# Re-pacing of the fill matmuls and of the per-step order on the tensor, scalar and vector engines in the differential-attention loop

A Trainium2 kernel in raw Bass, reviewed for correctness before it was run.

## The reference

~~~python
import math
import jax, jax.numpy as jnp
from jax import lax
import numpy as np
D_MODEL = 1024
BATCH = 1
SEQ = 512
DEPTH = 1
CHUNK = 64
Q_BLOCK = 128
N_HEADS = 8
HEAD_DIM = 64
ATTN_WIDTH = N_HEADS * 2 * HEAD_DIM
POOL_WINDOWS = (2, 4, 8, 16)
POOL_GROUP = 128
N_POOL_GROUPS = len(POOL_WINDOWS)
POOL_WIDTH = N_POOL_GROUPS * POOL_GROUP
IN_WIDTH = 3 * ATTN_WIDTH + POOL_WIDTH
N_BRANCHES = 2
N_BUCKETS = 32
MAX_DISTANCE = 128
MEM_LEN = 256
X_HEADS = 4
X_HEAD_DIM = D_MODEL // X_HEADS
N_EXPERTS = 32
TOP_K = 4
D_FF = D_MODEL
SWIGLU_ALPHA = 1.702
SWIGLU_LIMIT = 7.0
MOE_BLOCK = 128
EPS = 1e-6
kernel_name = "hybrid_diffattn_pool_moe_chunk_causal"
def rms_norm(x, g):
    xf = x.astype(jnp.float32)
    y = xf * lax.rsqrt(jnp.mean(xf * xf, axis=-1, keepdims=True) + EPS)
    return (y * g.astype(jnp.float32)).astype(x.dtype)
def t5_bucket(rel):
    nb = N_BUCKETS // 2
    ret = (rel > 0).astype(jnp.int32) * nb
    n = jnp.abs(rel)
    max_exact = nb // 2
    nf = jnp.maximum(n, 1).astype(jnp.float32)
    large = max_exact + (jnp.log(nf / max_exact) / math.log(MAX_DISTANCE / max_exact)
                         * (nb - max_exact)).astype(jnp.int32)
    large = jnp.minimum(large, nb - 1)
    return ret + jnp.where(n < max_exact, n, large)
def diff_attention(q, k, v, lam, rel_bias):
    S = q.shape[1]
    scale = HEAD_DIM ** -0.5
    pos = jnp.arange(S, dtype=jnp.int32)
    table = rel_bias.astype(jnp.float32)
    outs = []
    for start in range(0, S, Q_BLOCK):
        end = start + Q_BLOCK
        qb = q[:, start:end]
        kb = k[:, :end]
        vb = v[:, :end]
        qpos = pos[start:end]
        kpos = pos[:end]
        logits = jnp.einsum('bqhmd,bkhmd->bmhqk', qb, kb).astype(jnp.float32) * scale
        bias = jnp.transpose(table[t5_bucket(kpos[None, :] - qpos[:, None])], (2, 0, 1))
        allowed = (kpos[None, :] // CHUNK) <= (qpos[:, None] // CHUNK)
        logits = jnp.where(allowed, logits + bias, -jnp.inf)
        p = jax.nn.softmax(logits, axis=-1)
        w = p[:, 0] - lam * p[:, 1]
        outs.append(jnp.einsum('bhqk,bkhd->bqhd', w.astype(v.dtype), vb))
    return jnp.concatenate(outs, axis=1)
def multiscale_pool(u):
    S = u.shape[1]
    uf = u.astype(jnp.float32)
    cs = jnp.pad(jnp.cumsum(uf, axis=1), ((0, 0), (1, 0), (0, 0)))
    t = jnp.arange(1, S + 1, dtype=jnp.float32)
    outs = []
    for g, w in enumerate(POOL_WINDOWS):
        sl = slice(g * POOL_GROUP, (g + 1) * POOL_GROUP)
        c = cs[..., sl]
        upper = c[:, 1:]
        lower = jnp.pad(c[:, :S + 1 - w], ((0, 0), (w - 1, 0), (0, 0)))
        mean = (upper - lower) / jnp.minimum(t, float(w))[None, :, None]
        outs.append(mean - uf[..., sl])
    return jnp.stack(outs, axis=2).astype(u.dtype)
def memory_cross_attention(h, m, w_q, w_kv, w_o):
    B, S, D = h.shape
    M = m.shape[1]
    q = (h @ w_q).reshape(B, S, X_HEADS, X_HEAD_DIM)
    kv = (m @ w_kv).reshape(B, M, 2, X_HEADS, X_HEAD_DIM)
    logits = jnp.einsum('bshd,bmhd->bhsm', q, kv[:, :, 0]).astype(jnp.float32) * (X_HEAD_DIM ** -0.5)
    p = jax.nn.softmax(logits, axis=-1)
    o = jnp.einsum('bhsm,bmhd->bshd', p.astype(h.dtype), kv[:, :, 1]).reshape(B, S, D)
    return o @ w_o
def moe_ffn(h, w_router, b_router, w_gu, b_gu, w_down, b_down):
    B, S, D = h.shape
    N = B * S
    hf = h.reshape(N, D)
    logits = (hf @ w_router).astype(jnp.float32) + b_router.astype(jnp.float32)
    top_val, top_idx = lax.top_k(logits, TOP_K)
    gates = jax.nn.softmax(top_val, axis=-1)
    expert = top_idx.reshape(-1).astype(jnp.int32)
    token = jnp.repeat(jnp.arange(N, dtype=jnp.int32), TOP_K)
    gate = gates.reshape(-1)
    counts = jnp.bincount(expert, length=N_EXPERTS)
    padded = (counts + MOE_BLOCK - 1) // MOE_BLOCK * MOE_BLOCK
    start = jnp.cumsum(counts) - counts
    pend = jnp.cumsum(padded)
    pstart = pend - padded
    order = jnp.argsort(expert)
    e_sorted = expert[order]
    rank = jnp.arange(N * TOP_K, dtype=jnp.int32) - start[e_sorted]
    dest = pstart[e_sorted] + rank
    R = N * TOP_K + N_EXPERTS * MOE_BLOCK
    row_token = jnp.zeros((R,), jnp.int32).at[dest].set(token[order])
    row_gate = jnp.zeros((R,), jnp.float32).at[dest].set(gate[order])
    n_blocks = R // MOE_BLOCK
    block_start = jnp.arange(n_blocks, dtype=pend.dtype) * MOE_BLOCK
    block_expert = jnp.minimum(jnp.searchsorted(pend, block_start, side='right'), N_EXPERTS - 1)
    xs = hf[row_token].reshape(n_blocks, MOE_BLOCK, D)
    def expert_block(args):
        xb, e = args
        gu = xb @ w_gu[e] + b_gu[e]
        x_glu = jnp.minimum(gu[:, :D_FF], SWIGLU_LIMIT)
        x_lin = jnp.clip(gu[:, D_FF:], -SWIGLU_LIMIT, SWIGLU_LIMIT)
        act = x_glu * jax.nn.sigmoid(SWIGLU_ALPHA * x_glu) * (x_lin + 1)
        return act @ w_down[e] + b_down[e]
    ys = lax.map(expert_block, (xs, block_expert)).reshape(R, D)
    out = jax.ops.segment_sum(ys * row_gate[:, None].astype(ys.dtype), row_token, num_segments=N)
    return out.reshape(B, S, D)
def setup_inputs(seed: int = 0) -> dict:
    key = jax.random.key(seed)
    ks = iter(jax.random.split(key, 40))
    L = DEPTH
    f32 = jnp.float32
    def nrm(shape, scale):
        return jax.random.normal(next(ks), shape, f32) * scale
    def gain(shape):
        return 1.0 + nrm(shape, 0.05)
    return {
        "x": nrm((BATCH, SEQ, D_MODEL), 1.0),
        "mem": nrm((BATCH, MEM_LEN, D_MODEL), 1.0),
        "norm_mix_g": gain((L, D_MODEL)),
        "w_in": nrm((L, D_MODEL, IN_WIDTH), D_MODEL ** -0.5),
        "lambda_q1": nrm((L, HEAD_DIM), 0.1),
        "lambda_k1": nrm((L, HEAD_DIM), 0.1),
        "lambda_q2": nrm((L, HEAD_DIM), 0.1),
        "lambda_k2": nrm((L, HEAD_DIM), 0.1),
        "rel_bias": nrm((N_BUCKETS, N_HEADS), 0.5),
        "subln_g": gain((L, 2 * HEAD_DIM)),
        "w_attn_up": nrm((L, ATTN_WIDTH, D_MODEL), ATTN_WIDTH ** -0.5),
        "pool_mix": nrm((L, N_POOL_GROUPS, POOL_GROUP, POOL_GROUP), POOL_GROUP ** -0.5),
        "pool_scale": 1.0 + nrm((L, POOL_WIDTH), 0.1),
        "w_pool_up": nrm((L, POOL_WIDTH, D_MODEL), POOL_WIDTH ** -0.5),
        "w_gate": nrm((L, D_MODEL, N_BRANCHES * D_MODEL), D_MODEL ** -0.5),
        "b_gate": nrm((L, N_BRANCHES * D_MODEL), 0.1),
        "w_out": nrm((L, D_MODEL, D_MODEL), D_MODEL ** -0.5),
        "norm_x_g": gain((L, D_MODEL)),
        "norm_mem_g": gain((L, D_MODEL)),
        "w_xq": nrm((L, D_MODEL, D_MODEL), D_MODEL ** -0.5),
        "w_xkv": nrm((L, D_MODEL, 2 * D_MODEL), D_MODEL ** -0.5),
        "w_xo": nrm((L, D_MODEL, D_MODEL), D_MODEL ** -0.5),
        "norm_ffn_g": gain((L, D_MODEL)),
        "w_router": nrm((L, D_MODEL, N_EXPERTS), D_MODEL ** -0.5),
        "b_router": nrm((L, N_EXPERTS), 0.01),
        "w_gu": nrm((L, N_EXPERTS, D_MODEL, 2 * D_FF), D_MODEL ** -0.5),
        "b_gu": nrm((L, N_EXPERTS, 2 * D_FF), 0.01),
        "w_down": nrm((L, N_EXPERTS, D_FF, D_MODEL), D_FF ** -0.5),
        "b_down": nrm((L, N_EXPERTS, D_MODEL), 0.01),
        "final_norm_g": gain((D_MODEL,)),
    }
def reference(x, mem, norm_mix_g, w_in, lambda_q1, lambda_k1, lambda_q2, lambda_k2, rel_bias,
              subln_g, w_attn_up, pool_mix, pool_scale, w_pool_up, w_gate, b_gate, w_out,
              norm_x_g, norm_mem_g, w_xq, w_xkv, w_xo, norm_ffn_g, w_router, b_router,
              w_gu, b_gu, w_down, b_down, final_norm_g):
    B, S, D = x.shape
    for l in range(DEPTH):
        h = rms_norm(x, norm_mix_g[l])
        proj = h @ w_in[l]
        q = proj[..., :ATTN_WIDTH].reshape(B, S, N_HEADS, 2, HEAD_DIM)
        k = proj[..., ATTN_WIDTH:2 * ATTN_WIDTH].reshape(B, S, N_HEADS, 2, HEAD_DIM)
        v = proj[..., 2 * ATTN_WIDTH:3 * ATTN_WIDTH].reshape(B, S, N_HEADS, 2 * HEAD_DIM)
        u = proj[..., 3 * ATTN_WIDTH:]
        lam_init = 0.8 - 0.6 * math.exp(-0.3 * l)
        lam = (jnp.exp(jnp.sum(lambda_q1[l].astype(jnp.float32) * lambda_k1[l].astype(jnp.float32)))
               - jnp.exp(jnp.sum(lambda_q2[l].astype(jnp.float32) * lambda_k2[l].astype(jnp.float32)))
               + lam_init)
        a = diff_attention(q, k, v, lam, rel_bias)
        a = rms_norm(a, subln_g[l]) * (1.0 - lam_init)
        y_a = a.reshape(B, S, ATTN_WIDTH) @ w_attn_up[l]
        pooled = multiscale_pool(u)
        mixed = jnp.einsum('bsgc,gcd->bsgd', pooled, pool_mix[l]).reshape(B, S, POOL_WIDTH)
        y_b = (mixed * pool_scale[l]) @ w_pool_up[l]
        g = jax.nn.sigmoid(h @ w_gate[l] + b_gate[l]).reshape(B, S, N_BRANCHES, D)
        merged = g[:, :, 0] * y_a + g[:, :, 1] * y_b
        x = x + merged @ w_out[l]
        hx = rms_norm(x, norm_x_g[l])
        m = rms_norm(mem, norm_mem_g[l])
        x = x + memory_cross_attention(hx, m, w_xq[l], w_xkv[l], w_xo[l])
        hf = rms_norm(x, norm_ffn_g[l])
        x = x + moe_ffn(hf, w_router[l], b_router[l], w_gu[l], b_gu[l], w_down[l], b_down[l])
    return rms_norm(x, final_norm_g)
_drawn_inputs = setup_inputs
def setup_inputs(seed=0):
    import zlib
    import numpy as np
    out = dict(_drawn_inputs(seed))
    spreads = {}
    factors = {'norm_x_g': 4.396, 'b_gu': 8.0, 'b_down': 8.0}
    for name, (base, spread) in spreads.items():
        noise = np.random.default_rng([zlib.crc32(name.encode()), seed]).standard_normal(out[name].shape)
        drawn = base * np.exp(spread * noise) if base else spread * noise
        out[name] = __import__('jax').numpy.asarray(drawn.astype(out[name].dtype))
    for name, factor in factors.items():
        out[name] = (out[name] * factor).astype(out[name].dtype)
    return out
~~~

## The kernel before

This version passed the check below.

Parts that the change does not touch are left out, as marked.

~~~python
import math
from contextlib import ExitStack
import concourse.bass as bass
from concourse import mybir
from concourse.alu_op_type import AluOpType as ALU
F32 = mybir.dt.float32
F32R = mybir.dt.float32r
BF16 = mybir.dt.bfloat16
I32 = mybir.dt.int32
U32 = mybir.dt.uint32
ACT = mybir.ActivationFunctionType
AX = mybir.AxisListType
P = 128
D = 1024
KT = D // P
T = 512
TT = T // P
HEADS = 8
HD = 64
WINDOWS = (2, 4, 8, 16)
PAD = 16
CHUNK = 64
MEM = 256
XH = 4
E = 32
TOPK = 4
CAP = 96
EXTRA = T * TOPK // CAP
BLOCKS = E + EXTRA + 1
EPS = 1e-6
LAM_INIT = 0.8 - 0.6 * math.exp(0.0)
RELW = 640
NEG = -1e30
LIMIT = 7.0
ALPHA = 1.702
RING = 4
RAWS = 6
FIRST = 3
QTS = (0, 3, 1, 2)
UW = 2048
KB = 1024
SB0 = 16512
GROUPS = [("u", 1, 2, "dve"), ("q", 1, 2, "act"), ("k", 1, 2, "act"), ("v", 1, 2, "act"),
# ... lines 44 to 49 left out
class Chunk:
    def __init__(self, name, c, index, first_unit, units, emptier, order):
        self.name, self.c, self.index = name, c, index
        self.first_unit, self.units = first_unit, units
        self.end_unit = first_unit + units
        self.emptier = emptier
        self.emptied = order + 1
        self.bank = 4 * (index % 2)
def plan_chunks():
    chunks, unit, emptied = [], 0, {"act": 0, "dve": 0, "fill": 0}
    for name, n, units, emptier in GROUPS:
        for _ in range(n):
            c = sum(ch.name == name for ch in chunks)
            chunks.append(Chunk(name, c, len(chunks), unit, units, emptier, emptied[emptier]))
            unit += units
            emptied[emptier] += 1
    return chunks, unit
CHUNKS, DENSE_UNITS = plan_chunks()
assert DENSE_UNITS % RING == 0
OF = {name: [c for c in CHUNKS if c.name == name] for name, *_ in GROUPS}
FILL = OF["q"][1:] + OF["k"][1:] + OF["v"][1:] + OF["g0"]
TILE_MMS = 3 * KT
CHUNK_MMS = 4 * TILE_MMS
STEPS = HEADS * TT
def filled(it):
    if it >= STEPS + 2:
        return CHUNK_MMS * len(FILL)
    return min(17 * max(min(it + 1, 17), 0) + 9 * max(it - 16, 0), CHUNK_MMS * len(FILL))
def unit_filled(u):
    n = u - FILL[0].first_unit
    return CHUNK_MMS * (n // 2) + (3 * TILE_MMS + TILE_MMS // 2 if n % 2 == 0 else CHUNK_MMS)
VEC_ROWS = (("norm_mix_g", 8), ("norm_x_g", 8), ("norm_mem_g", 8), ("norm_ffn_g", 8), ("b_gate", 16),
            ("pool_scale", 4), ("subln_g", 1))
def bucket(rel):
    n = abs(rel)
    large = min(8 + sum(n * n >= 64 * 2 ** j for j in range(1, 9)), 15)
    return (16 if rel > 0 else 0) + (n if n < 8 else large)
def bucket_runs():
    runs = []
    for c in range(RELW):
        b = bucket(c - (T - 1))
        if runs and runs[-1][0] == b:
            runs[-1][2] = c + 1
        else:
            runs.append([b, c, c + 1])
    return runs
BUCKET_RUNS = bucket_runs()
def vec_column(name):
    at = 0
    for n, rows in VEC_ROWS:
        if n == name:
            return at
        at += rows
    raise KeyError(name)
def build(nc, A, out):
    with ExitStack() as ctx:
# ... lines 106 to 116 left out
        def sem(name):
            return ctx.enter_context(nc.semaphore(name))
# ... lines 119 to 142 left out
        X = at("X", 160, [P, TT, D])
# ... lines 144 to 256 left out
        ps = ctx.enter_context(nc.psum_tensor("ps", [P, 8, 512], F32))
        hf_rows = nc.dram_tensor("hf_rows", [T + CAP, D], F32, kind="Internal").ap()
        slot_table = nc.dram_tensor("slot_table", [CAP * BLOCKS, 2], I32, kind="Internal").ap()
        moe_rows = nc.dram_tensor("moe_rows", [T + CAP, D], F32, kind="Internal").ap()
        bias_rows = nc.dram_tensor("bias_rows", [HEADS, P, RELW], F32, kind="Internal").ap()
# ... lines 262 to 313 left out
        NORM_X, NORM_MEM, NORM_HX, NORM_FFN, NORM_OUT = range(5)
        SQ_BEFORE = {NORM_X: 0, NORM_MEM: TT, NORM_HX: TT + 2, NORM_FFN: 2 * TT + 2}
        W = {"q": (A["w_in"][0], 0), "k": (A["w_in"][0], D), "v": (A["w_in"][0], 2 * D), "u": (A["w_in"][0], 3 * D),
# ... lines 317 to 319 left out
        UNITS = [(ch, h) for ch in CHUNKS for h in range(ch.units)]
        MAIN, TAIL = DENSE_UNITS - 4, DENSE_UNITS
# ... lines 322 to 327 left out
        def _(sp):
            for t in range(TT):
                sp.dma_start(x_raw[:, t, :], A["x"][0, t * P:(t + 1) * P, :]).then_inc(x_in[t], 16)
            sp.wait_ge(vecs_in, 16 * len(VEC_ROWS))
            def dense_unit(u):
                ch, half = UNITS[u]
# ... lines 334 to 383 left out
        def _(pool):
# ... lines 385 to 403 left out
            for b, c0, c1 in BUCKET_RUNS:
                g.tensor_copy(biasrep[:, :, c0:c1], relrow[:, b, :].unsqueeze(2).broadcast_to([P, HEADS, c1 - c0])
                              ).then_inc(biasrep_ready, 1)
            pool.wait_ge(biasrep_ready, len(BUCKET_RUNS))
            pool.dma_start(bias_rows.rearrange("h p c -> p h c"), biasrep[:, :, :]).then_inc(biasrep_out, 16)
            pool.wait_ge(biasrep_out, 16)
# ... lines 410 to 422 left out
            for st in range(STEPS):
                pool.wait_ge(exp_ready, 2 * st + 2)
                g.tensor_scalar(aeps[:, st:st + 1], att[:, st % 8, 4:5], att[:, st % 8, 4:5], 2 * HD * EPS, ALU.mult,
                                ALU.mult).then_inc(aeps_ready, 1)
# ... lines 427 to 431 left out
                g.tensor_tensor(ascale[:, st:st + 1], aeps[:, st:st + 1], mhalf[:, :], ALU.pow
                                ).then_inc(ascale_ready, 1)
                h = (st + 3) // TT + 1
                if st % TT == 1 and h < HEADS:
                    pool.wait_ge(z_ready, 2 * TT * (h - 1))
                    load_bias(h)
                if st % TT == 3 and h < HEADS:
                    mask_bias(h)
            pool.wait_ge(av_ps, STEPS)
            g.memset(zeros[:, :], 0.0).then_inc(zeros_ready, 1)
            pool.wait_ge(mix_lo, 4)
            pool.wait_ge(mix_hi, 4)
            for t in range(MEM // P):
                pool.dma_start(mem_raw[:, t, :], A["mem"][0, t * P:(t + 1) * P, :]).then_inc(mem_in, 16)
            pool.wait_ge(unit_used, OF["xv"][-1].end_unit)
            pool.dma_start(X[:, :, :], A["x"][0].rearrange("(t p) d -> p t d", p=P)).then_inc(x_again, 16)
            pool.wait_ge(turned, 3 * KT)
# ... lines 449 to 565 left out
        def _(act):
            s = nc.scalar
            prepared = [0]
            def prep(u):
                act.wait_ge(raw_landed[u % RING], landed(u))
                if u >= RING:
                    act.wait_ge(unit_used, u - RING + 1)
                s.activation(whi[:, u % RING, :], raw[:, u % RING, :], ACT.Copy).then_inc(hi_done, 1)
            def prep_to(end):
                while prepared[0] < min(end, DENSE_UNITS + RING):
                    prep(prepared[0])
                    prepared[0] += 1
            def squares(which, tiles, src, junk):
                for t in tiles:
                    if t > 0:
                        act.wait_ge(sq_done, SQ_BEFORE[which] + t)
                    s.activation(junk, src(t), ACT.Square, accum_out=stat[:, which, t:t + 1]).then_inc(sq_done, 1)
            def turn_evac(turn, base, hi, gcol):
                for k in range(KT):
                    act.wait_ge(turned, KT * turn + k + 1)
                    s.activation(hi[:, k, :], ps[:, (base + k) % 8, :], ACT.Copy, scale=vecT[:, gcol + k:gcol + k + 1]
                                 ).then_inc(turn_hi, 1)
            def read_chunk(ch, tile, last=4, extra=None, held_back=0):
                act.wait_ge(unit_used, ch.end_unit)
                if extra:
                    act.wait_ge(*extra)
                for i in range(last):
                    ins = tile(i, ps[:, ch.bank + i, :])
                ins.then_inc(act_emptied, 1)
                prep_to(ch.end_unit + RING - held_back)
            row = 0
            for name, rows in VEC_ROWS:
                act.dma_start(vecs[row:row + rows, :], A[name][0].rearrange("(r p) -> r p", p=P)).then_inc(vecs_in, 16)
                row += rows
            for t in range(TT):
                act.wait_ge(x_in[t], 16)
                if t > 0:
                    act.wait_ge(sq_done, t)
                s.activation(junk0[:, :], x_raw[:, t, :], ACT.Square, accum_out=stat[:, NORM_X, t:t + 1]
                             ).then_inc(sq_done, 1)
            prep_to(2)
            act.wait_ge(vec_ready, 1)
            turn_evac(0, OF["u"][0].bank, hThi, vec_column("norm_mix_g"))
            act.wait_ge(lam_dots, 1)
            s.activation(lam4[:, 2:4], lam4[:, 0:2], ACT.Exp).then_inc(lam_exp, 1)
            prep_to(OF["u"][0].end_unit + RING)
            read_chunk(OF["q"][0], lambda i, b: s.activation(qa[:, i, :], b, ACT.Copy, scale=-HD ** -0.5))
            act.wait_ge(biasrep_out, 16)
            read_chunk(OF["k"][0], lambda i, b: s.activation(kT[:, i, :], b, ACT.Copy))
            read_chunk(OF["v"][0], lambda i, b: s.activation(
                v[:, 0:4, i, :], b.rearrange("p (h d) -> p h d", h=4), ACT.Copy))
            def read_tile(n):
                if n % 4 == 3:
                    act.wait_ge(unit_used, FILL[n // 4].end_unit)
                else:
                    act.wait_ge(tile_filled, 3 * (n // 4) + n % 4 + 1)
                i, b = n % 4, ps[:, 6 + n % 2, :]
                if n < 4:
                    s.activation(qa[:, 4 + i, :], b, ACT.Copy, scale=-HD ** -0.5).then_inc(tile_emptied, 1)
                elif n < 8:
                    s.activation(kT[:, 4 + i, :], b, ACT.Copy).then_inc(tile_emptied, 1)
                elif n < 12:
                    s.activation(v[:, 4:8, i, :], b.rearrange("p (h d) -> p h d", h=4), ACT.Copy
                                 ).then_inc(tile_emptied, 1)
                else:
                    act.wait_ge(aT_ps, n - 12 + 1)
                    s.activation(branch[:, n - 12, :], b, ACT.Copy).then_inc(tile_emptied, 1)
            def turn_head(h):
                act.wait_ge(aT_ps, h + 1)
                s.activation(aThi[:, h, :], ps[:, 5, :], ACT.Copy, scale=gsub).then_inc(aT_hi, 1)
            read = 0
            for it in range(STEPS + 4):
                if it < STEPS:
                    n = P * (QTS[it % TT] + 1)
                    act.wait_ge(z_ready, 2 * it + 2)
                    for m in range(2):
                        s.activation(zexp[:, it % 2, m, 0:n], zexp[:, it % 2, m, 0:n], ACT.Exp, scale=-1.0,
                                     bias=att[:, it % 8, m:m + 1], accum_out=att[:, it % 8, 4 + m:5 + m]
                                     ).then_inc(exp_ready, 1)
                st = it - 1
                if 0 <= st < STEPS:
                    kb = QTS[st % TT] + 1
                    act.wait_ge(wT_ps, st + 1)
                    if st >= 2:
                        act.wait_ge(av_ps, st - 1)
                    s.activation(wtsT[:, st % 2, 0:kb, :], ps[:, 2, 0:kb * P].rearrange(
                        "p (k q) -> p k q", k=kb), ACT.Copy).then_inc(wT_ready, 1)
                st = it - 3
                if 0 <= st < STEPS:
                    act.wait_ge(av_ps, st + 1)
                    if st > 0:
                        act.wait_ge(asq_ready, st)
                    s.activation(asq[:, :], ps[:, 3 + st % 2, 0:P], ACT.Square, accum_out=ssa[:, st:st + 1]
                                 ).then_inc(asq_ready, 1)
                if it % TT == 0 and it >= 2 * TT:
                    turn_head(it // TT - 2)
                while read < 4 * len(FILL) and filled(it - 1) >= TILE_MMS * (read + 1):
                    read_tile(read)
                    read += 1
                while prepared[0] < FILL[-1].end_unit + RING and filled(it - 2) >= unit_filled(prepared[0] - RING):
                    prep(prepared[0])
                    prepared[0] += 1
            turn_head(HEADS - 1)
            bg = vec_column("b_gate")
            for k in range(KT):
                act.wait_ge(tile_emptied, 12 + k + 1)
                s.activation(branch[:, k, :], branch[:, k, :], ACT.Sigmoid, bias=vecT[:, bg + k:bg + k + 1]
                             ).then_inc(gate0_ready, 1)
            act.wait_ge(zeros_ready, 1)
            for t in range(TT):
                act.dma_start(moe_rows[t * P:(t + 1) * P, :], zeros[:, :]).then_inc(rows_zeroed, 16)
            act.dma_start(moe_rows[T:, :], zeros[0:CAP, :]).then_inc(rows_zeroed, 16)
            act.dma_start(hf_rows[T:, :], zeros[0:CAP, :]).then_inc(rows_zeroed, 16)
            for i in range(4):
                s.activation(mixhi[:, i, :], mixT[:, i, :], ACT.Copy).then_inc(mix_hi, 1)
            prep_to(FILL[-1].end_unit + RING)
            for ch in OF["ya"]:
                act.wait_ge(dve_emptied, ch.emptied)
                prep_to(ch.end_unit + RING)
            act.wait_ge(mem_in, 16 * (MEM // P))
            act.wait_ge(rows_zeroed, 16 * (TT + 2))
            squares(NORM_MEM, range(MEM // P), lambda t: mem_raw[:, t, :], junk_mem[:, :])
            def gate1_evac(ch):
                read_chunk(ch, lambda i, b: s.activation(
                    gate1[:, 4 * ch.c + i, :], b, ACT.Sigmoid,
                    bias=vecT[:, bg + 8 + 4 * ch.c + i:bg + 8 + 4 * ch.c + i + 1]))
            gate1_evac(OF["g1"][0])
            mg = vec_column("norm_mem_g")
            for k in range(KT):
                act.wait_ge(turned, KT + k // 2 * 2 + 2)
                s.activation(mThi[:, k, :], ps[:, OF["mt"][0].bank + k // 2, k % 2 * MEM:(k % 2 + 1) * MEM], ACT.Copy,
                             scale=vecT[:, mg + k:mg + k + 1]).then_inc(turn_hi, 1)
            gate1_evac(OF["g1"][1])
            for ch in OF["yb"]:
                act.wait_ge(dve_emptied, ch.emptied)
                prep_to(ch.end_unit + RING)
            for k in range(KT):
                act.wait_ge(merged_f, k + 1)
                s.activation(mergedhi[:, k, :], branch[:, k, :], ACT.Copy).then_inc(merged_h, 1)
            for ch in OF["xk"]:
                read_chunk(ch, lambda i, b: s.activation(kxT[:, 4 * ch.c + i, :], b[:, 0:MEM], ACT.Copy),
# ... lines 707 to 709 left out
            for half in range(2):
                act.wait_ge(dve_emptied, OF["out"][half].emptied)
                squares(NORM_HX, (2 * half, 2 * half + 1), lambda t: X[:, t, :], junk_x[:, :])
                if half == 0:
# ... lines 714 to 719 left out
            def cross_out(h):
                for j in range(2):
                    act.wait_ge(xo_ps, 2 * h + j + 1)
                    s.activation(oThi[:, 2 * h + j, :], ps[:, 4 + j, :], ACT.Copy).then_inc(xo_hi, 1)
            for it in range(XH * TT + 1):
                if it < XH * TT:
                    act.wait_ge(xneg, it + 1)
                    s.activation(ex[:, it % 4, :], ps[:, it % 2, 0:MEM], ACT.Exp, bias=xst[:, it % 4, 0:1],
                                 accum_out=xst[:, it % 4, 1:2]).then_inc(xexp, 1)
                st = it - 1
                if 0 <= st < XH * TT:
# ... lines 731 to 734 left out
                    s.activation(pT[:, h % 2, :, qt * P:(qt + 1) * P], ps[:, 2 + st % 2, 0:MEM].rearrange(
                        "p (k q) -> p k q", k=2), ACT.Copy).then_inc(xpT_ready, 1)
                if st % TT == TT - 1 and st >= TT:
                    cross_out(st // TT - 1)
# ... lines 739 to 741 left out
            for half in range(2):
                act.wait_ge(dve_emptied, OF["xo"][half].emptied)
                squares(NORM_FFN, (2 * half, 2 * half + 1), lambda t: X[:, t, :], junk_ffn[:, :])
                if half == 0:
# ... lines 746 to 749 left out
            for k in range(KT):
                act.wait_ge(hfT_ps, k + 1)
                s.activation(hfT[:, k, :], ps[:, (OF["xo"][0].bank + k) % 8, :], ACT.Copy).then_inc(hfT_ready, 1)
            act.wait_ge(rlT_ps, 1)
            s.activation(logitT[:, :], ps[0:E, OF["xo"][0].bank, :], ACT.Copy).then_inc(rlT_ready, 1)
            prep_to(DENSE_UNITS + RING)
            act.wait_ge(top_sub, 1)
            s.activation(gatew[:, :], gatew[:, :], ACT.Exp).then_inc(top_exp, 1)
            def hi(m, raw_value, used_value):
                act.wait_ge(raw_landed[m % RAWS], raw_value)
                act.wait_ge(unit_used, used_value)
                s.activation(whi[:, m % RING, :], raws[m % RAWS], ACT.Copy).then_inc(hi_done, 1)
            def gate(i1):
                act.wait_ge(glu_ready, i1)
                s.activation(sig[:, :], glu[:, :], ACT.Sigmoid, scale=ALPHA).then_inc(sig_ready, 1)
            def x_part(i1):
                act.wait_ge(x_turned, i1)
# ... lines 767 to 777 left out
            U = DENSE_UNITS
# ... lines 779 to 820 left out
        def _(dve):
# ... lines 822 to 824 left out
            def link(ins):
                links[0] += 1
                ins.then_inc(chain, 1)
                dve.wait_ge(chain, links[0])
            def prep_to(end):
                while prepared[0] < min(end, DENSE_UNITS + RING):
                    u = prepared[0]
# ... lines 832 to 878 left out
            ch = OF["u"][0]
            dve.wait_ge(unit_used, ch.end_unit)
            dve.wait_ge(first_in, 16)
            for g, w in enumerate(WINDOWS):
                cur, spare = 0, [1, 2]
                ins = v_.tensor_copy(padded[0][:, PAD:], ps[:, ch.bank + g, :])
                if g == len(WINDOWS) - 1:
                    ins.then_inc(dve_emptied, 1)
                    dve.wait_ge(dve_emptied, ch.emptied)
                else:
                    link(ins)
                shift = 1
                while shift < w:
                    nxt = spare[0] if cur != spare[0] else spare[1]
                    lo_col = 2 * shift
# ... lines 894 to 896 left out
                tmp = padded[spare[0] if cur != spare[0] else spare[1]]
                link(v_.scalar_tensor_tensor(out=mixT[:, g, :], in0=padded[cur][:, PAD:], scalar=1.0 / w,
                                             in1=padded[0][:, PAD:], op0=ALU.mult, op1=ALU.subtract))
                link(v_.tensor_tensor(tmp[:, PAD:2 * PAD], padded[cur][:, PAD:2 * PAD], first16[:, g, :], ALU.mult))
                v_.tensor_tensor(mixT[:, g, 0:PAD], tmp[:, PAD:2 * PAD], padded[0][:, PAD:2 * PAD],
                                 ALU.subtract).then_inc(pool_ready, 1)
                dve.wait_ge(pool_ready, g + 1)
            prep_to(OF["v"][0].end_unit + RING - 2)
            pcol = vec_column("pool_scale")
            for g in range(4):
                dve.wait_ge(pool_ps, g + 1)
                v_.tensor_scalar(mixT[:, g, :], ps[:, OF["pm"][0].bank + g, :], vecT[:, pcol + g:pcol + g + 1], None,
                                 ALU.mult).then_inc(mix_ready, 1)
            dve.wait_ge(mix_ready, 4)
            v_.memset(newton[:, 0, 0:1], 0.0).then_inc(dve_emptied, 1)
            prep_to(OF["v"][0].end_unit + RING)
            def turn_head(h):
                dve.wait_ge(aT_hi, h + 1)
                v_.scalar_tensor_tensor(out=aTlo[:, h, :], in0=ps[:, 5, :], scalar=gsub,
                                        in1=aThi[:, h, :].bitcast(F32), op0=ALU.mult, op1=ALU.subtract
                                        ).then_inc(aT_lo, 1)
            for it in range(STEPS + 4):
                if it < STEPS:
                    h, b, n = it // TT, it % 2, P * (QTS[it % TT] + 1)
                    if it >= 2:
                        dve.wait_ge(w_ready, it - 1)
                    dve.wait_ge(logits_ps, it + 1)
                    dve.wait_ge(bias_masked, h + 1)
                    for m in range(2):
                        v_.tensor_tensor_reduce(zexp[:, b, m, 0:n], ps[:, m, 0:n], relbias[:, h % 2, T - n:T],
                                                1.0, 3e38, ALU.add, ALU.min, att[:, it % 8, m:m + 1]
                                                ).then_inc(z_ready, 1)
                st = it - 4
                if 0 <= st < STEPS:
                    h, qt = st // TT, QTS[st % TT]
                    dve.wait_ge(ascale_ready, st + 1)
                    v_.tensor_scalar(qa[:, h, qt * P:(qt + 1) * P], ps[:, 3 + st % 2, 0:P], ascale[:, st:st + 1], None,
                                     ALU.mult).then_inc(av_read, 1)
                st = it - 1
                if 0 <= st < STEPS:
                    b, n, a = st % 2, P * (QTS[st % TT] + 1), st % 8
                    dve.wait_ge(exp_ready, 2 * st + 2)
                    link(v_.reciprocal(att[:, a, 6:7], att[:, a, 5:6]))
                    link(v_.tensor_scalar(att[:, a, 7:8], att[:, a, 6:7], att[:, a, 4:5], lam4[:, 4:5],
                                          ALU.mult, ALU.mult))
                    if st >= 2:
                        dve.wait_ge(wT_ps, st - 1)
                    v_.scalar_tensor_tensor(out=wts[:, b, 0:n], in0=zexp[:, b, 1, 0:n], scalar=att[:, a, 7:8],
                                            in1=zexp[:, b, 0, 0:n], op0=ALU.mult, op1=ALU.add).then_inc(w_ready, 1)
                if it % TT == 1 and it > 2 * TT:
                    turn_head(it // TT - 2)
                while prepared[0] < FILL[-1].end_unit + RING and filled(it - 3) >= unit_filled(prepared[0] - RING):
                    prep_to(prepared[0] + 1)
            turn_head(HEADS - 1)
            for i in range(4):
                dve.wait_ge(mix_hi, i + 1)
                v_.tensor_tensor(mixlo[:, i, :], mixT[:, i, :], mixhi[:, i, :].bitcast(F32),
                                 ALU.subtract).then_inc(mix_lo, 1)
            prep_to(FILL[-1].end_unit + RING)
            for ch in OF["ya"]:
                dve.wait_ge(gate0_ready, 4 * ch.c + 4)
                dve.wait_ge(unit_used, ch.end_unit)
                for i in range(4):
                    c = branch[:, 4 * ch.c + i, :]
                    ins = v_.tensor_tensor(c, ps[:, ch.bank + i, :], c, ALU.mult)
                ins.then_inc(dve_emptied, 1)
                prep_to(ch.end_unit + RING)
            dve.wait_ge(dve_emptied, OF["ya"][-1].emptied)
            norm(NORM_MEM, range(MEM // P), lambda t: mem_raw[:, t, :], lambda t: mem_raw[:, t, :])
            prep_to(OF["g1"][0].end_unit + RING)
            mg = vec_column("norm_mem_g")
            for k in range(KT):
                dve.wait_ge(turn_hi, KT + k // 2 * 2 + 2)
                ins = v_.scalar_tensor_tensor(
                    out=mTlo[:, k, :], in0=ps[:, OF["mt"][0].bank + k // 2, k % 2 * MEM:(k % 2 + 1) * MEM],
                    scalar=vecT[:, mg + k:mg + k + 1], in1=mThi[:, k, :].bitcast(F32), op0=ALU.mult, op1=ALU.subtract)
            ins.then_inc(dve_emptied, 1)
            prep_to(OF["g1"][-1].end_unit + RING)
            for ch in OF["yb"]:
                dve.wait_ge(act_emptied, OF["g1"][ch.c].emptied)
                dve.wait_ge(unit_used, ch.end_unit)
                for i in range(4):
                    c = gate1[:, 4 * ch.c + i, :]
                    ins = v_.tensor_tensor(c, ps[:, ch.bank + i, :], c, ALU.mult)
                ins.then_inc(dve_emptied, 1)
                dve.wait_ge(dve_emptied, ch.emptied)
                prep_to(ch.end_unit + RING)
                for i in range(4):
# ... lines 985 to 992 left out
            def residual(half, ch, first_done, count):
                if half == 0:
                    dve.wait_ge(first_done, count)
                else:
                    dve.wait_ge(unit_used, ch.end_unit)
                for i in range(2):
                    x = X[:, 2 * half + i, :]
                    ins = v_.tensor_tensor(x, ps[:, ch.bank + 2 * i:ch.bank + 2 * i + 2, :].rearrange(
                        "p b n -> p (b n)"), x, ALU.add)
                ins.then_inc(dve_emptied, 1)
            for half in range(2):
                residual(half, OF["out"][half], out_first, 1)
# ... lines 1005 to 1060 left out
            def gate(i1, used_value, between=None):
# ... lines 1062 to 1064 left out
                v_.tensor_scalar(lin[:, :], ps[0:CAP, 2:4, :].rearrange("p b n -> p (b n)"), LIMIT, -LIMIT, ALU.min,
                                 ALU.max).then_inc(gu_read, 1)
                if between is not None:
                    between()
# ... lines 1069 to 1159 left out
            U = DENSE_UNITS
# ... lines 1161 to 1199 left out
        def _(pe):
# ... lines 1201 to 1205 left out
            def free_banks(ch):
                if ch.name == "ya":
                    pe.wait_ge(av_read, STEPS)
                    pe.wait_ge(tile_emptied, 4 * len(FILL))
                elif ch.index >= 2:
                    old = CHUNKS[ch.index - 2]
                    pe.wait_ge(act_emptied if old.emptier == "act" else dve_emptied, old.emptied)
            def dense(ch, act_hi, act_lo, feature_major, ready=None, n=T, tiles=4):
                free_banks(ch)
# ... lines 1215 to 1255 left out
            def turn(base, src, ready, before, done, second=None):
                for pair in range(2):
                    for k0 in (0, KT // 2):
                        if pair == 0 and k0 and second is not None:
                            pe.wait_ge(*second)
                        for t in (2 * pair, 2 * pair + 1):
# ... lines 1262 to 1267 left out
            pe.wait_ge(const_ready, 2)
            pe.wait_ge(vecs_in, 16 * len(VEC_ROWS))
            t_.transpose(ps[:, 6, 0:53], vecs[:, :], ident[0:53, 0:53]).then_inc(vec_ps, 1)
            pe.wait_ge(vec_ready, 1)
            turn(OF["u"][0].bank, [x_raw[:, t, :] for t in range(TT)], norm_ready, 0, turned)
            halves = (KT // 2, KT)
            dense(OF["u"][0], hThi, hTlo, True, (turn_lo, halves))
            dense(OF["q"][0], hThi, hTlo, True)
            dense(OF["k"][0], hThi, hTlo, True)
            dense(OF["v"][0], hThi, hTlo, False)
            pe.wait_ge(poolw_in, 16)
            pe.wait_ge(pool_ready, 4)
            free_banks(OF["pm"][0])
            for g in range(4):
                t_.matmul(ps[:, OF["pm"][0].bank + g, :], poolw[:, g, :], mixT[:, g, :], start=True, stop=True
                          ).then_inc(pool_ps, 1)
            pe.wait_ge(act_emptied, OF["v"][0].emptied)
            pe.wait_ge(dve_emptied, OF["pm"][0].emptied)
            def fill():
                for c, ch in enumerate(FILL):
                    for i in range(4):
                        n = 4 * c + i
                        if n >= 2:
                            pe.wait_ge(tile_emptied, n - 1)
                        for half in range(2):
                            u = ch.first_unit + half
                            if i == 0:
                                pe.wait_ge(lo_done, u + 1)
                            for kk in range(4):
                                k = 4 * half + kk
                                if ch.name != "v":
                                    col = kk * 512 + i * P
                                    first = (whi[:, u % RING, col:col + P], wlo[:, u % RING, col:col + P])
# ... lines 1301 to 1310 left out
                                mm = t_.matmul(dst, first[1], second[0], start=False, stop=k == KT - 1)
                                if kk == 3 and i == 3:
                                    mm.then_inc(unit_used, 1)
                                elif k == KT - 1:
# ... lines 1315 to 1317 left out
            issued = [0]
            def fill_to(count):
                while issued[0] < count:
                    next(filler)
                    issued[0] += 1
            def logits(st):
                h, qt = st // TT, QTS[st % TT]
                n = P * (qt + 1)
                if st >= 1:
                    pe.wait_ge(z_ready, 2 * st)
                if st == HEADS // 2 * TT:
                    pe.wait_ge(tile_emptied, 8)
                for m in range(2):
                    mm = t_.matmul(ps[:, m, 0:n], qa[m * HD:(m + 1) * HD, h, qt * P:(qt + 1) * P],
                                   kT[m * HD:(m + 1) * HD, h, 0:n], start=True, stop=True)
                mm.then_inc(logits_ps, 1)
            logits(0)
            def turn_head(h):
                pe.wait_ge(av_read, TT * (h + 1))
                if h >= 1:
                    pe.wait_ge(aT_lo, h)
                for q in range(TT):
                    tr = t_.transpose(ps[:, 5, q * P:(q + 1) * P], qa[:, h, q * P:(q + 1) * P], ident[:, :])
                tr.then_inc(aT_ps, 1)
            for it in range(STEPS + 2):
                third = (filled(it) - filled(it - 1)) // 3
                if it % TT == 0 and it >= 2 * TT:
                    turn_head(it // TT - 2)
                if it + 1 < STEPS:
                    logits(it + 1)
                fill_to(filled(it - 1) + third)
                st = it - 1
                if 0 <= st < STEPS:
                    pe.wait_ge(w_ready, st + 1)
                    if st >= 1:
                        pe.wait_ge(wT_ready, st)
                    for kb in range(QTS[st % TT] + 1):
                        tr = t_.transpose(ps[:, 2, kb * P:(kb + 1) * P], wts[:, st % 2, kb * P:(kb + 1) * P],
                                          ident[:, :])
                    tr.then_inc(wT_ps, 1)
                fill_to(filled(it - 1) + 2 * third)
                st = it - 2
                if 0 <= st < STEPS:
                    h = st // TT
                    pe.wait_ge(wT_ready, st + 1)
                    if st >= 2:
                        pe.wait_ge(av_read, st - 1)
                    if st == HEADS // 2 * TT:
                        pe.wait_ge(tile_emptied, 12)
                    qt = QTS[st % TT]
                    for kb in range(qt + 1):
                        mm = t_.matmul(ps[:, 3 + st % 2, 0:P], wtsT[:, st % 2, kb, :], v[:, h, kb, :],
                                       start=kb == 0, stop=kb == qt)
                    mm.then_inc(av_ps, 1)
                if it < STEPS:
                    fill_to(filled(it))
            fill_to(filled(STEPS + 2))
            turn_head(HEADS - 1)
            for ch in OF["ya"]:
                dense(ch, aThi, aTlo, True, (aT_lo, (4, 8)))
            dense(OF["g1"][0], hThi, hTlo, True)
            mt = OF["mt"][0]
            free_banks(mt)
            for t in range(MEM // P):
                pe.wait_ge(norm_ready, TT + t + 1)
                for k in range(KT):
                    tr = t_.transpose(ps[:, mt.bank + k // 2, k % 2 * MEM + t * P:k % 2 * MEM + (t + 1) * P],
                                      mem_raw[:, t, k * P:(k + 1) * P], ident[:, :])
                    if t == MEM // P - 1:
                        tr.then_inc(turned, 1)
            dense(OF["g1"][1], hThi, hTlo, True)
# ... lines 1389 to 1396 left out
            dense_by_tokens(OF["out"], mergedhi, mergedlo, out_first)
            pe.wait_ge(dve_emptied, OF["out"][0].emptied)
            turn(OF["xq"][0].bank, [xn[:, t, :] for t in range(TT)], norm_ready, TT + MEM // P, turned, (dve_emptied, OF["out"][1].emptied))
            for ch in OF["xq"]:
                dense(ch, hxThi, hxTlo, True, (turn_lo, (KT + KT // 2, 2 * KT)))
            pe.wait_ge(act_emptied, OF["xq"][-1].emptied)
            def cross_logits(st):
                h, qt = st // TT, st % TT
# ... lines 1405 to 1436 left out
            dense_by_tokens(OF["xo"], oThi, oTlo, xo_first)
            pe.wait_ge(dve_emptied, OF["xo"][0].emptied)
            turn(OF["xo"][0].bank, hf_tile, hf_ready, 0, hfT_ps, (dve_emptied, OF["xo"][1].emptied))
            pe.wait_ge(wr_in, 16)
            ROUTER, TURNED = OF["xo"][0].bank, OF["xo"][0].bank + 1
# ... lines 1442 to 1520 left out
            U = DENSE_UNITS
# ... lines 1522 to 1537 left out
INPUTS = ["x", "mem", "norm_mix_g", "w_in", "lambda_q1", "lambda_k1", "lambda_q2", "lambda_k2", "rel_bias",
# ... lines 1539 to 1544 left out
def kernel(**inputs):
# ... lines 1546 to 1550 left out
    for name, a in list(((n, inputs[n]) for n in INPUTS)) + list(shape_constants(np).items()):
        a = np.ascontiguousarray(a)
        arrays[f"in_{name}"] = a
        handles[name] = nc.dram_tensor(f"in_{name}", a.shape, mybir.dt.from_np(a.dtype), kind="ExternalInput").ap()
    out = nc.dram_tensor("out", (1, T, D), F32, kind="ExternalOutput").ap()
# ... lines 1556 to 1559 left out
~~~

## The change

The attention loop hides the remaining dense projections (second halves of q, k and v, and the first gate) between attention steps. This change starts that fill before the first logits, spreads it evenly with one batch per step, and drops the splitting into thirds. On the scalar engine the transposed-weight copy and the square move ahead of the exponentials, the copy lags one step more, and tile evacuation follows at a longer distance. The vector engine forms the weights before it scales the older outputs, and weight preparation is limited to one unit per step.

~~~diff
--- before.py
+++ after.py
@@ -73,9 +73,9 @@
 STEPS = HEADS * TT
 def filled(it):
     if it >= STEPS + 2:
         return CHUNK_MMS * len(FILL)
-    return min(17 * max(min(it + 1, 17), 0) + 9 * max(it - 16, 0), CHUNK_MMS * len(FILL))
+    return min(16 * max(min(it + 2, 18), 0) + 9 * max(it - 16, 0), CHUNK_MMS * len(FILL))
 def unit_filled(u):
     n = u - FILL[0].first_unit
     return CHUNK_MMS * (n // 2) + (3 * TILE_MMS + TILE_MMS // 2 if n % 2 == 0 else CHUNK_MMS)
 VEC_ROWS = (("norm_mix_g", 8), ("norm_x_g", 8), ("norm_mem_g", 8), ("norm_ffn_g", 8), ("b_gate", 16),
@@ -612,9 +612,9 @@
             read_chunk(OF["q"][0], lambda i, b: s.activation(qa[:, i, :], b, ACT.Copy, scale=-HD ** -0.5))
             act.wait_ge(biasrep_out, 16)
             read_chunk(OF["k"][0], lambda i, b: s.activation(kT[:, i, :], b, ACT.Copy))
             read_chunk(OF["v"][0], lambda i, b: s.activation(
-                v[:, 0:4, i, :], b.rearrange("p (h d) -> p h d", h=4), ACT.Copy))
+                v[:, 0:4, i, :], b.rearrange("p (h d) -> p h d", h=4), ACT.Copy), held_back=2)
             def read_tile(n):
                 if n % 4 == 3:
                     act.wait_ge(unit_used, FILL[n // 4].end_unit)
                 else:
@@ -634,16 +634,9 @@
                 act.wait_ge(aT_ps, h + 1)
                 s.activation(aThi[:, h, :], ps[:, 5, :], ACT.Copy, scale=gsub).then_inc(aT_hi, 1)
             read = 0
             for it in range(STEPS + 4):
-                if it < STEPS:
-                    n = P * (QTS[it % TT] + 1)
-                    act.wait_ge(z_ready, 2 * it + 2)
-                    for m in range(2):
-                        s.activation(zexp[:, it % 2, m, 0:n], zexp[:, it % 2, m, 0:n], ACT.Exp, scale=-1.0,
-                                     bias=att[:, it % 8, m:m + 1], accum_out=att[:, it % 8, 4 + m:5 + m]
-                                     ).then_inc(exp_ready, 1)
-                st = it - 1
+                st = it - 2
                 if 0 <= st < STEPS:
                     kb = QTS[st % TT] + 1
                     act.wait_ge(wT_ps, st + 1)
                     if st >= 2:
@@ -656,14 +649,21 @@
                     if st > 0:
                         act.wait_ge(asq_ready, st)
                     s.activation(asq[:, :], ps[:, 3 + st % 2, 0:P], ACT.Square, accum_out=ssa[:, st:st + 1]
                                  ).then_inc(asq_ready, 1)
-                if it % TT == 0 and it >= 2 * TT:
+                if it < STEPS:
+                    n = P * (QTS[it % TT] + 1)
+                    act.wait_ge(z_ready, 2 * it + 2)
+                    for m in range(2):
+                        s.activation(zexp[:, it % 2, m, 0:n], zexp[:, it % 2, m, 0:n], ACT.Exp, scale=-1.0,
+                                     bias=att[:, it % 8, m:m + 1], accum_out=att[:, it % 8, 4 + m:5 + m]
+                                     ).then_inc(exp_ready, 1)
+                if it % TT == 1 and it > 2 * TT:
                     turn_head(it // TT - 2)
-                while read < 4 * len(FILL) and filled(it - 1) >= TILE_MMS * (read + 1):
+                while read < 4 * len(FILL) and filled(it - 2) >= TILE_MMS * (read + 1):
                     read_tile(read)
                     read += 1
-                while prepared[0] < FILL[-1].end_unit + RING and filled(it - 2) >= unit_filled(prepared[0] - RING):
+                if prepared[0] < FILL[-1].end_unit + RING and filled(it - 2) >= unit_filled(prepared[0] - RING):
                     prep(prepared[0])
                     prepared[0] += 1
             turn_head(HEADS - 1)
             bg = vec_column("b_gate")
@@ -908,9 +908,8 @@
                 v_.tensor_scalar(mixT[:, g, :], ps[:, OF["pm"][0].bank + g, :], vecT[:, pcol + g:pcol + g + 1], None,
                                  ALU.mult).then_inc(mix_ready, 1)
             dve.wait_ge(mix_ready, 4)
             v_.memset(newton[:, 0, 0:1], 0.0).then_inc(dve_emptied, 1)
-            prep_to(OF["v"][0].end_unit + RING)
             def turn_head(h):
                 dve.wait_ge(aT_hi, h + 1)
                 v_.scalar_tensor_tensor(out=aTlo[:, h, :], in0=ps[:, 5, :], scalar=gsub,
                                         in1=aThi[:, h, :].bitcast(F32), op0=ALU.mult, op1=ALU.subtract
@@ -925,14 +924,8 @@
                     for m in range(2):
                         v_.tensor_tensor_reduce(zexp[:, b, m, 0:n], ps[:, m, 0:n], relbias[:, h % 2, T - n:T],
                                                 1.0, 3e38, ALU.add, ALU.min, att[:, it % 8, m:m + 1]
                                                 ).then_inc(z_ready, 1)
-                st = it - 4
-                if 0 <= st < STEPS:
-                    h, qt = st // TT, QTS[st % TT]
-                    dve.wait_ge(ascale_ready, st + 1)
-                    v_.tensor_scalar(qa[:, h, qt * P:(qt + 1) * P], ps[:, 3 + st % 2, 0:P], ascale[:, st:st + 1], None,
-                                     ALU.mult).then_inc(av_read, 1)
                 st = it - 1
                 if 0 <= st < STEPS:
                     b, n, a = st % 2, P * (QTS[st % TT] + 1), st % 8
                     dve.wait_ge(exp_ready, 2 * st + 2)
@@ -942,11 +935,17 @@
                     if st >= 2:
                         dve.wait_ge(wT_ps, st - 1)
                     v_.scalar_tensor_tensor(out=wts[:, b, 0:n], in0=zexp[:, b, 1, 0:n], scalar=att[:, a, 7:8],
                                             in1=zexp[:, b, 0, 0:n], op0=ALU.mult, op1=ALU.add).then_inc(w_ready, 1)
+                st = it - 4
+                if 0 <= st < STEPS:
+                    h, qt = st // TT, QTS[st % TT]
+                    dve.wait_ge(ascale_ready, st + 1)
+                    v_.tensor_scalar(qa[:, h, qt * P:(qt + 1) * P], ps[:, 3 + st % 2, 0:P], ascale[:, st:st + 1], None,
+                                     ALU.mult).then_inc(av_read, 1)
                 if it % TT == 1 and it > 2 * TT:
                     turn_head(it // TT - 2)
-                while prepared[0] < FILL[-1].end_unit + RING and filled(it - 3) >= unit_filled(prepared[0] - RING):
+                if prepared[0] < FILL[-1].end_unit + RING and filled(it - 2) >= unit_filled(prepared[0] - RING):
                     prep_to(prepared[0] + 1)
             turn_head(HEADS - 1)
             for i in range(4):
                 dve.wait_ge(mix_hi, i + 1)
@@ -1281,9 +1280,8 @@
             for g in range(4):
                 t_.matmul(ps[:, OF["pm"][0].bank + g, :], poolw[:, g, :], mixT[:, g, :], start=True, stop=True
                           ).then_inc(pool_ps, 1)
             pe.wait_ge(act_emptied, OF["v"][0].emptied)
-            pe.wait_ge(dve_emptied, OF["pm"][0].emptied)
             def fill():
                 for c, ch in enumerate(FILL):
                     for i in range(4):
                         n = 4 * c + i
@@ -1330,23 +1328,24 @@
                 for m in range(2):
                     mm = t_.matmul(ps[:, m, 0:n], qa[m * HD:(m + 1) * HD, h, qt * P:(qt + 1) * P],
                                    kT[m * HD:(m + 1) * HD, h, 0:n], start=True, stop=True)
                 mm.then_inc(logits_ps, 1)
+            fill_to(filled(-1) // 2)
+            pe.wait_ge(dve_emptied, OF["pm"][0].emptied)
             logits(0)
+            fill_to(filled(-1))
             def turn_head(h):
                 pe.wait_ge(av_read, TT * (h + 1))
                 if h >= 1:
                     pe.wait_ge(aT_lo, h)
                 for q in range(TT):
                     tr = t_.transpose(ps[:, 5, q * P:(q + 1) * P], qa[:, h, q * P:(q + 1) * P], ident[:, :])
                 tr.then_inc(aT_ps, 1)
             for it in range(STEPS + 2):
-                third = (filled(it) - filled(it - 1)) // 3
                 if it % TT == 0 and it >= 2 * TT:
                     turn_head(it // TT - 2)
                 if it + 1 < STEPS:
                     logits(it + 1)
-                fill_to(filled(it - 1) + third)
                 st = it - 1
                 if 0 <= st < STEPS:
                     pe.wait_ge(w_ready, st + 1)
                     if st >= 1:
@@ -1354,9 +1353,8 @@
                     for kb in range(QTS[st % TT] + 1):
                         tr = t_.transpose(ps[:, 2, kb * P:(kb + 1) * P], wts[:, st % 2, kb * P:(kb + 1) * P],
                                           ident[:, :])
                     tr.then_inc(wT_ps, 1)
-                fill_to(filled(it - 1) + 2 * third)
                 st = it - 2
                 if 0 <= st < STEPS:
                     h = st // TT
                     pe.wait_ge(wT_ready, st + 1)
@@ -1368,10 +1366,9 @@
                     for kb in range(qt + 1):
                         mm = t_.matmul(ps[:, 3 + st % 2, 0:P], wtsT[:, st % 2, kb, :], v[:, h, kb, :],
                                        start=kb == 0, stop=kb == qt)
                     mm.then_inc(av_ps, 1)
-                if it < STEPS:
-                    fill_to(filled(it))
+                fill_to(filled(it))
             fill_to(filled(STEPS + 2))
             turn_head(HEADS - 1)
             for ch in OF["ya"]:
                 dense(ch, aThi, aTlo, True, (aT_lo, (4, 8)))
~~~

## The check

The check is the build for the chip, then a run in the instruction-level simulator with its race detector on. The run must end, and the outputs must be finite and agree with the reference within bounds. The ways it can end:

A. it passes
B. a data race: two accesses to the same memory (SBUF, PSUM or DRAM) that nothing orders, a PSUM bank conflict among them
C. a semaphore race: a wait that different increments can meet, or an increment or clear that is not ordered with a wait and can change what the wait sees
D. deadlock or hang: instructions wait on each other for ever, whether the build finds the cycle, the simulator stops, or the run times out
E. NaN or inf turns up in an output or on the way
F. wrong values: finite, but they differ from the reference by more than the check allows
G. a read of memory that was never written or still holds another tile's data, or an access out of bounds
H. the build refuses the kernel: no space, an operand or instruction that the hardware rules do not allow, or a check of the builder such as low-precision accumulation
I. the chip stops the program with an error

## The review, before the run

**Sizes.** `STEPS` is 32 and `TILE_MMS` is 24. `read_tile` handles n<4 (q), n<8 (k), n<12 (v), then `branch[:, n - 12, :]` for `KT` = 8 tiles. That makes 20 tiles, 5 chunks and 480 fill matmuls. The new `filled` gives 0 at -2, 16 at -1, 288 at 16, 423 at 31, 432 at 32 and 441 at 33. Only `it >= STEPS + 2` (34) jumps to 480.

**Least trusted: the end of the ACT loop.** The loop is `for it in range(STEPS + 4)`, so the last `it` is 35.
- Evacuation is now gated by `filled(it - 2) >= TILE_MMS * (read + 1)`. On the last trip this is `filled(33)` = 441.
- Tile 17 needs 432 and is read at it=34. Tile 18 needs 456 and tile 19 needs 480, and neither is ever reached.
- The old gate used `filled(it - 1)`, which is `filled(34)` = 480 on the last trip. It drained all 20 tiles.
- Nothing after the loop drains the rest: `turn_head(HEADS - 1)` leads straight into the gate loop. `tile_emptied` therefore stops at 18.
- ACT runs the sigmoid for k=0..5 (waits 13..18), then blocks for ever at k=6 on `act.wait_ge(tile_emptied, 12 + k + 1)` = 19. Only ACT increments that semaphore.
- PE finishes its fill, because tile 19 needs only `tile_emptied` 18. It then blocks in `free_banks` for "ya" on `pe.wait_ge(tile_emptied, 4 * len(FILL))` = 20.
- DVE blocks on `mix_hi`, which ACT produces after the gate loop. Pool blocks on `mix_lo`.

**Could anything fail earlier?**
- Head 4 logits: PE at it=15 waits `tile_emptied` 8. Tile 7 needs 192 = `filled(10)`, so ACT reads it at it=12. Safe.
- Head 4 AV: PE at it=18 waits `tile_emptied` 12. Tile 11 needs 288 = `filled(16)`, so ACT reads it at it=18. Ahead of it ACT needs `wT_ps` 17, `av_ps` 16 and `z_ready` 38, all supplied by PE work through it=17 and DVE's z at it=18. No cycle.
- Bank 2: transposes of st wait `wT_ready` st. The ACT copy of st-1 now runs at ACT it=st+1, and its inputs come from earlier PE trips. Safe.
- `wtsT[st % 2]`: the ACT copy still waits `av_ps` st-1. Safe.
- Banks 3 and 4: AV of st waits `av_read` st-1. DVE's scaling follows `ascale_ready`, which follows the ACT square. Moving it after the weights keeps that chain.
- `zexp` and `att`: z of `it` still waits `w_ready` it-1. It still follows av of it-5 in DVE order, so Pool's read of the old `att` slot is ordered.
- Bank 5: PE `turn_head` runs at it%4==0, ACT and DVE at it%4==1, chained by `aT_ps`, `aT_hi` and `aT_lo`. Safe.
- Early fill: it writes banks 6 and 7 only after `act_emptied` for v. The pool mix uses banks 0..3, and `dve_emptied` for pm is still awaited before `logits(0)`. No bank conflict.
- Weight ring: units 8 and 9 are ready before the loop on both engines (`held_back=2` on ACT, `RING - 2` on DVE). Units 10 and 11 come at it=0 and 1 and are needed at it=5. Units 12 and 13 come at 6 and 7, needed at 11. Units 14 and 15 come at 12 and 13, needed at 17 and 18. Units 16 and 17 come at 18 and 19, needed near 27. The `if` in place of `while` starves nothing.
- `branch` over `qa`: `aT_ps` n-11 is still awaited and available at each read that does happen.
- Shapes, dtypes and arithmetic of each instruction are unchanged.

The schedule is sound until the tail, where the two unread gate tiles stop the kernel before it writes any output.

Chances: A 2%, B 2%, C 1%, D 93%, E 0.5%, F 0.5%, G 0.5%, H 0.5%, I 0%.

Forecast: D.

## The result

The version deadlocked.

~~~text
DeadlockException: Deadlock detected!
simulate(): machine quiescent with 13 timeline(s) still parked — deadlock:
  core 0 I-1643: parked on SemWait { wait: SyncWait { sync_type: semaphore, id: 163, ant_name: Some("tile_emptied"), wait_mode: sem_ge_imm, wait_value: Some(19), wait_reg: None }, receive_overhead_ns: 8 }
  core 0 I-1645: parked on DeviceAcquire { device: Engine { engine: Activation, component: WAIT_STAGE }, role: OTHER, parts: DeviceParts { mask: 65535, mode: 0 } }
  core 0 I-1647: parked on DeviceAcquire { device: Engine { engine: Activation, component: WAIT_STAGE }, role: OTHER, parts: DeviceParts { mask: 65535, mode: 0 } }
  core 0 I-231: parked on SemWait { wait: SyncWait { sync_type: semaphore, id: 107, ant_name: Some("lo_done"), wait_mode: sem_ge_imm, wait_value: Some(21), wait_reg: None }, receive_overhead_ns: 0 }
  core 0 I-2901: parked on SemWait { wait: SyncWait { sync_type: semaphore, id: 144, ant_name: Some("mix_hi"), wait_mode: sem_ge_imm, wait_value: Some(1), wait_reg: None }, receive_overhead_ns: 7 }
  core 0 I-2903: parked on DeviceAcquire { device: Engine { engine: DVE, component: WAIT_STAGE }, role: OTHER, parts: DeviceParts { mask: 65535, mode: 0 } }
  core 0 I-2905: parked on DeviceAcquire { device: Engine { engine: DVE, component: WAIT_STAGE }, role: OTHER, parts: DeviceParts { mask: 65535, mode: 0 } }
  core 0 I-2907: parked on DeviceAcquire { device: Engine { engine: DVE, component: WAIT_STAGE }, role: OTHER, parts: DeviceParts { mask: 65535, mode: 0 } }
  core 0 I-2909: parked on DeviceAcquire { device: Engine { engine: DVE, component: WAIT_STAGE }, role: OTHER, parts: DeviceParts { mask: 65535, mode: 0 } }
  core 0 I-2911: parked on DeviceAcquire { device: Engine { engine: DVE, component: WAIT_STAGE }, role: OTHER, parts: DeviceParts { mask: 65535, mode: 0 } }
  core 0 I-2913: parked on DeviceAcquire { device: Engine { engine: DVE, component: WAIT_STAGE }, role: OTHER, parts: DeviceParts { mask: 65535, mode: 0 } }
  core 0 I-5114: parked on SemWait { wait: SyncWait { sync_type: semaphore, id: 163, ant_name: Some("tile_emptied"), wait_mode: sem_ge_imm, wait_value: Some(20), wait_reg: None }, receive_overhead_ns: 12 }
  core 0 I-868: parked on SemWait { wait: SyncWait { sync_type: semaphore, id: 145, ant_name: Some("mix_lo"), wait_mode: sem_ge_imm, wait_value: Some(4), wait_reg: None }, receive_overhead_ns: 8 }
  The program has branches, so an instruction said to be still to come may never run.
[cut]
~~~

## The repair

A later version passed the same check. Against the failing version:

~~~diff
--- before.py
+++ after.py
@@ -659,18 +659,21 @@
                                      ).then_inc(exp_ready, 1)
                 if it % TT == 1 and it > 2 * TT:
                     turn_head(it // TT - 2)
                 while read < 4 * len(FILL) and filled(it - 2) >= TILE_MMS * (read + 1):
                     read_tile(read)
                     read += 1
                 if prepared[0] < FILL[-1].end_unit + RING and filled(it - 2) >= unit_filled(prepared[0] - RING):
                     prep(prepared[0])
                     prepared[0] += 1
+            while read < 4 * len(FILL):
+                read_tile(read)
+                read += 1
             turn_head(HEADS - 1)
             bg = vec_column("b_gate")
             for k in range(KT):
                 act.wait_ge(tile_emptied, 12 + k + 1)
                 s.activation(branch[:, k, :], branch[:, k, :], ACT.Sigmoid, bias=vecT[:, bg + k:bg + k + 1]
                              ).then_inc(gate0_ready, 1)
             act.wait_ge(zeros_ready, 1)
             for t in range(TT):
                 act.dma_start(moe_rows[t * P:(t + 1) * P, :], zeros[:, :]).then_inc(rows_zeroed, 16)
~~~

## Why

**The fault.** ACT evacuates the fill tiles inside `for it in range(STEPS + 4)`, so the last trip is it=35. The change moved the gate from `filled(it - 1)` to this:

`while read < 4 * len(FILL) and filled(it - 2) >= TILE_MMS * (read + 1):`

On the last trip the gate now sees `filled(33)` = 16·18 + 9·17 = 441. The function returns the full 480 only for `it >= STEPS + 2` = 34. Tile 17 needs 24·18 = 432, which `filled(32)` reaches exactly, so it is read at it=34. Tile 18 needs 456 and tile 19 needs 480. The program never issues `read_tile(18)` or `read_tile(19)`.

The old gate saw `filled(34)` = 480 on the last trip and drained all twenty tiles. The old formula also gives only 442 at 33, and the new one also jumps to 480 at 34. By this arithmetic the shifted gate, with the loop end unchanged, is the cause, and the new rate in `filled` is not. No run separates the two.

**Code order on each engine, and where each stops.** In the lines shown, only `read_tile`, on ACT, increments `tile_emptied`. Eighteen calls leave it at 18.

- ACT: the loop, then `turn_head(HEADS - 1)`, then the gate loop with `act.wait_ge(tile_emptied, 12 + k + 1)`. Trips k=0 to 5 wait for 13 to 18 and pass. Trip k=6 waits for 19, which is I-1643. No later ACT line shown calls `read_tile`.
- PE: the step loop, `fill_to(filled(STEPS + 2))`, `turn_head(HEADS - 1)`, then `dense` for "ya". The fill can finish, because tile 19 needs only `tile_emptied` 18. `free_banks` then runs `pe.wait_ge(tile_emptied, 4 * len(FILL))`, a wait for 20, which is I-5114.
- DVE: after its own `turn_head(HEADS - 1)` it runs `dve.wait_ge(mix_hi, i + 1)`. ACT issues the `mix_hi` copies after the gate loop, so DVE stops at 1, which is I-2901.
- Pool: `pool.wait_ge(mix_lo, 4)` needs DVE's subtractions after that wait. This is I-868.
- I-231 waits for `lo_done` 21, and its code line is among those left out. The value fits: unit 20 needs `unit_filled(16)` = 468 > 441, so DVE prepares it only at the `prep_to` after the `mix_lo` loop.

This is less a ring of waits than a missing producer. Two of the parked waits ask for counts that no remaining instruction can supply, and the other engines stop behind them.

**The repair.** It adds this between the loop and `turn_head(HEADS - 1)` on ACT:

`while read < 4 * len(FILL):` with `read_tile(read)` and `read += 1`

This issues the two missing copies, so `tile_emptied` reaches 20. The position makes no new cycle.

- Tile 19 waits for `unit_used` at the end of the last fill chunk and for `aT_ps` 8.
- PE supplies both before its wait in `free_banks`: the fill and then its own `turn_head(HEADS - 1)`.
- That transpose waits for `av_read` 32 and `aT_lo` 7. DVE produces these by it=35 and it=33, without the drain.

It is a cure. The last two gate tiles now reach `branch`, no wait is lowered or removed, and that version passed the check.

**What has nothing to do with it.** The repaired version keeps the early fill, `held_back=2`, the `if` in place of `while` for weight preparation, the dropped thirds and the new order of the exponentials and the scaling. The printed runs do not settle what any of these does for speed.

## On a chip

A chip would very probably hang as well: the two copies that would raise `tile_emptied` to 19 and 20 are absent from the instruction stream, so ACT and PE would wait until the execute times out. This rests on the code and on the Trainium skill's "Debugging Trainium Hangs", which names unsatisfiable semaphore waits as a cause of kernel hangs; a chip run is not shown (not run).

## The review in hindsight

The review was right in both letter and cause. The deciding step was to evaluate the new gate on the loop's last trip: "On the last trip this is `filled(33)` = 441", set against 456 and 480 for tiles 18 and 19. It then checked that nothing after the loop drains the rest, and compared the old gate's `filled(34)` = 480. That comparison explains why the earlier version passed.

It predicted `tile_emptied` stopping at 18, ACT waiting for 19, PE for 20, DVE on `mix_hi` and Pool on `mix_lo`. The four waits are in the tool message, which prints no count for `tile_emptied` but is consistent with 18. It did not list the wait on `lo_done` 21, which fits the stopped DVE and does not affect the forecast. No real flaw shows in the reasoning that led to the forecast.

## What to carry to other kernels

When a software-pipelined stage is given a longer lag, evaluate its gate on the last trip of the loop and count how many items have been issued by then. If any are left over, lengthen the loop or add a drain after it, and check that the added items' own waits can be met at that point. A schedule function that jumps to its full value at a late index can hide the leftover under the old lag and expose it under a lag one step longer. Compare the total of increments emitted with the largest value any engine waits for.
